# A change to a kernel

A Trainium2 kernel in raw Bass. Each change is traced through the code before it is run; then its result is given, and at the end why.

## The inputs

From the reference program:

~~~python
D_MODEL = 2048
BATCH = 1
SEQ = 512
DEPTH = 1
N_MIXERS = 3
HEAD_DIM = 64
N_HEADS = D_MODEL // HEAD_DIM
BRANCH = N_HEADS * HEAD_DIM
N_KV_A = N_HEADS // 8
KV_A = N_KV_A * HEAD_DIM
WINDOW = 128
BLOCK = 128
NORM_EPS = 1e-6
NEG = -1e30
A_COLS = BRANCH + 2 * KV_A + BRANCH
B_COLS = 4 * BRANCH
C_COLS = 4 * BRANCH + N_HEADS
DEPTH_2 = 2
MEM_TOKENS = 256
EPS = 1e-6
ROPE_THETA = 10000.0
Q_BLOCK = 128
MLA_HEADS = D_MODEL // 256
QK_NOPE_DIM = 128
QK_ROPE_DIM = 64
QK_HEAD_DIM = QK_NOPE_DIM + QK_ROPE_DIM
V_HEAD_DIM = 128
Q_LORA_RANK = D_MODEL // 4
KV_LORA_RANK = D_MODEL // 8
MLA_WIDTH = MLA_HEADS * V_HEAD_DIM
CONV_WIDTH = D_MODEL // 4
CONV_K = 3
MEM_HEADS = 4
MEM_HEAD_DIM = D_MODEL // 16
MEM_WIDTH = MEM_HEADS * MEM_HEAD_DIM
MIX_WIDTH = MLA_WIDTH + CONV_WIDTH + MEM_WIDTH
IN_SPLITS = (Q_LORA_RANK, KV_LORA_RANK, QK_ROPE_DIM, CONV_WIDTH, CONV_WIDTH, CONV_WIDTH, MEM_WIDTH, MIX_WIDTH)
_drawn_inputs = setup_inputs
def setup_inputs(seed=0):
    out = dict(first_inputs(seed))
    for name, value in second_inputs(seed + 1).items():
        if name != "x":
            out[name + "_2"] = value
    return out
def setup_inputs(seed=0):
    import zlib
    import numpy as np
    out = dict(_drawn_inputs(seed))
    spreads = {}
    factors = {'q_norm_g_2': 8.0, 'kv_norm_g_2': 8.0, 'mem_norm_g_2': 8.0, 'post_norm_g_2': 3.068}
    for name, (base, spread) in spreads.items():
        noise = np.random.default_rng([zlib.crc32(name.encode()), seed]).standard_normal(out[name].shape)
        drawn = base * np.exp(spread * noise) if base else spread * noise
        out[name] = __import__('jax').numpy.asarray(drawn.astype(out[name].dtype))
    for name, factor in factors.items():
        out[name] = (out[name] * factor).astype(out[name].dtype)
    return out
~~~

## The kernel

This version passes the check below. Parts that the changes do not touch are left out, as marked.

~~~python
def build(nc, xT, memT, mem, pos, gains, gain_row, sinks, consts, window, w1, w2, out):
    from contextlib import ExitStack
    import numpy as np
    import concourse.bass as bass
    from concourse import mybir
    F32, F32R, I32 = mybir.dt.float32, mybir.dt.float32r, mybir.dt.int32
    ACT = mybir.ActivationFunctionType
    ALU = mybir.AluOpType
    AX = mybir.AxisListType
    P = 128
    D, S, MEM = 2048, 512, 256
    KT, TB, MB = D // P, S // P, MEM // P
    EPS = 1e-6
    CW = KT * P
    HD, PAIRS, KVH = 64, 16, 4
    HALVES = (slice(0, HD), slice(HD, 2 * HD))
    PAIR1 = 4
    N1 = PAIR1 + 2 * PAIRS
    LAYERS, MLA, MH, CT = 2, 8, 4, 4
    WO, MEMORY, QL, KVL, KPE, CONV, QM, HEAD = 0, 16, 25, 29, 31, 32, 44, 48
    N2 = HEAD + 3 * MLA
    KEYS, VALUES, MVT = (1, 3, 5, 7), (8, 0, 2, 4, 6), (4, 3, 3, 3, 3)
# ... lines 23 to 32 left out
    IDENT, ONES, SLOPE, FREQ, PHASE, SIGN, C_COLS = 0, 128, 256, 288, 289, 290, 291
# ... lines 34 to 40 left out
    def chunk1(p, i=0):
        new = isinstance(i, int) and i == 0 and p < 2
        return Chunk(i * 2 + p, p % 2, i + p // 2, i + p // 2, None if new else 2)
    def chunk2(l, p, i=0, stride=0):
        slot = p % 2
# ... lines 46 to 54 left out
    FIRST = (slice(0, 512), slice(512, 1024), slice(1024, 2048))
# ... lines 56 to 59 left out
    ODD = KT // 2
# ... lines 61 to 70 left out
        slot = w % XR
# ... lines 72 to 75 left out
    with ctx:
        free = [(nc.sbuf_base + 63) // 64 * 64]
        def sb(name, cols, dt=F32, at=None):
# ... lines 79 to 82 left out
        raw = [sb(f"raw{s}", CW) for s in range(2)]
        hi = [sb(f"hi{s}", CW, F32R) for s in range(2)]
        lo = [sb(f"lo{s}", CW, F32R) for s in range(2)]
        h_hi, h_lo = sb("h_hi", KT * S, F32R), sb("h_lo", KT * S, F32R)
# ... lines 87 to 93 left out
        cst = sb("cst", C_COLS)
        gn = sb("gn", GL + LAYERS * GN)
        snk = sb("snk", 2 * PAIRS)
        cs = sb("cs", S)
        zt = sb("zt", S, at=free[0])
# ... lines 99 to 102 left out
        r_x, qt, r_h = sqacc, dg, g[:, (KT - 1) * S:KT * S]
# ... lines 104 to 106 left out
        k_hi_all, vall = sb("k_hi_all", KVH * S, F32R, at=m1), sb("vall", TB * 256, at=m1 + 8192)
        win = sb("win", TB * 256, at=m1 + 12288)
        angle, posi = sb("angle", 3 * S, at=m0), sb("posi", S, I32, at=m0 + 12288)
        turns, memrow1 = sb("turns", S, I32, at=m0 + 14336), sb("memrow1", D, at=m1 + 2048)
        memrow0, sqx = sb("memrow0", D, at=a0 + 8192), sb("sqx", 4 * S, at=a0)
        kt = sb("kt", 2 * S, at=a0)
# ... lines 113 to 118 left out
        k_lo_all = sb("k_lo_all", 2 * S, F32R, at=a0 + 11264)
# ... lines 120 to 134 left out
        ss, r_rows = st[:, 56:58], st[:, 58:62]
        ssq, tot = st[:, 80:96], st[:, 96:100]
        r_sq, r_scale, r_minus = (st[:, 64 + 4 * i:68 + 4 * i] for i in range(3))
        acc = [ctx.enter_context(nc.psum_tensor(f"acc{s}", [P, 512], F32)) for s in range(2)]
        ov = [ctx.enter_context(nc.psum_tensor(f"ov{s}", [P, 512], F32)) for s in range(2)]
        sc = ctx.enter_context(nc.psum_tensor("sc", [P, 2048], F32))
        def bank(b, n=512, off=0):
            return sc[:, 512 * b + off:512 * b + off + n]
        def tile(t, n=S):
            return slice(t * n, (t + 1) * n) if isinstance(t, int) else bass.ds(t * n, n)
# ... lines 145 to 149 left out
        def wait_row(engine, cg, b):
            if b < TB - 1:
                engine.wait_ge(row_done, cg * (TB - 1) + b + 1)
            else:
                engine.wait_ge(chunk_done, chunk2(LAYERS, cg * TB + b).n + 1)
        def col(c):
            return slice(c, c + 1) if isinstance(c, int) else bass.ds(c, 1)
        def sem(name):
            return ctx.enter_context(nc.semaphore(name))
# ... lines 159 to 165 stand in the diff
        waited = sem("waited")
        hi_done, lo_done, chunk_done = sem("hi_done"), sem("lo_done"), sem("chunk_done")
        evacuated = [sem("evacuated0"), sem("evacuated1")]
        squared, added, sums_done, ms_done, rs_done = (
            sem(n) for n in ("squared", "added", "sums_done", "ms_done", "rs_done"))
        x_squared, x_added = sem("x_squared"), sem("x_added")
        diag_done, r_done, norm_link, half_set = (sem(n) for n in ("diag_done", "r_done", "norm_link", "half_set"))
        h_hi_done, h_even, h_odd, h_done = (sem(n) for n in ("h_hi_done", "h_even", "h_odd", "h_done"))
        y_hi_done, y_done, h_half_read = sem("y_hi_done"), sem("y_done"), sem("h_half_read")
        mem_ss, r_mem_done = sem("mem_ss"), sem("r_mem_done")
        m_normed, m_hi_done, m_done, mk_in = (sem(n) for n in ("m_normed", "m_hi_done", "m_done", "mk_in"))
        scaled, x_new = sem("scaled"), sem("x_new")
        row_done, row_squared, row_scaled, row_link, row_ready = (
            sem(n) for n in ("row_done", "row_squared", "row_scaled", "row_link", "row_ready"))
        x_turned, post_row_in = sem("x_turned"), sem("post_row_in")
        rope_link, angle_done, sin_done, r_x_in = sem("rope_link"), sem("angle_done"), sem("sin_done"), sem("r_x_in")
        k_hi_in, k_lo_in, q_hi_done, q_split, sg_done = (sem(n) for n in ("k_hi_in", "k_lo_in", "q_hi_done", "q_split", "sg_done"))
        kcur_pad, kcur_done, vcur_done, v_in = sem("kcur_pad"), sem("kcur_done"), sem("vcur_done"), sem("v_in")
        scores1, soft1_link, shift1, exp1, probs1 = (
            sem(n) for n in ("scores1", "soft1_link", "shift1", "exp1", "probs1"))
        turned1, pt1_act, pt1_dve, values1, tanh1, y1 = (
            sem(n) for n in ("turned1", "pt1_act", "pt1_dve", "values1", "tanh1", "y1"))
        lat_normed, lat_hi_done, lat_done = sem("lat_normed"), sem("lat_hi_done"), sem("lat_done")
        kr_link, kr_hi_done, conv_link, u_pad = (sem(n) for n in ("kr_link", "kr_hi_done", "conv_link", "u_pad"))
        scores_m, soft_m_link, shift_m, exp_m, probs_m, turned_m, ptm_done, values_m, om_done = (
            sem(n) for n in ("scores_m", "soft_m_link", "shift_m", "exp_m", "probs_m", "turned_m", "ptm_done", "values_m", "om_done"))
        qk_hi_done, rot_link, qr_hi_done, qk_done, v_done = (sem(n) for n in ("qk_hi_done", "rot_link", "qr_hi_done", "qk_done", "v_done"))
        v_first_lo, v_second_hi, v_second_lo = sem("v_first_lo"), sem("v_second_hi"), sem("v_second_lo")
        scores2, soft2_link, shift2, exp2, probs2 = (sem(n) for n in ("scores2", "soft2_link", "shift2", "exp2", "probs2"))
        turned2, pt2_act, pt2_dve, values2, tanh2, gate_b, y_a, y_b = (
            sem(n) for n in ("turned2", "pt2_act", "pt2_dve", "values2", "tanh2", "gate_b", "y_a", "y_b"))
        pe_from_one, dve_from_one = (scores1, values1, values2), (y1, om_done, y_a)
        block = ctx.enter_context(nc.Block())
        @block.sync
        def _(sp):
            sp.dma_start(gn[:, :], gains).then_inc(gains_in, 16)
            def load(c, src, width=CW):
                if c.back is not None:
                    sp.wait_ge(lo_done, c.n + (1 - c.back))
                sp.dma_start(raw[c.slot][:, 0:width], src).then_inc(loaded[c.slot], 16)
# ... lines 206 to 230 stand in the diff
            for l in range(LAYERS):
                def load2(p, i=0, stride=0, width=CW):
                    c = chunk2(l, p, i, stride)
                    load(c, w2[:, bass.ds(c.n - N1, 1), 0:width], width)
                with sp.Fori(0, MEMORY // 2) as i:
                    for p in range(2):
                        load2(p, i, 2)
                for n, width in enumerate(MW):
# ... lines 239 to 251 left out
            for n in range(2 * TB):
                part = tile(n, D // 2)
                sp.wait_ge(row_ready, n + 1)
                sp.dma_start(out[:, part], g[:, part]).then_inc(out_stored, 16)
            sp.wait_ge(out_stored, 2 * TB * 16)
        @block.gpsimd
        def _(pool):
            def settle():
                pool.sem_inc(waited, 1)
            def add_square(to, no, slot):
                pool.wait_ge(squared, no + 1)
                pool.wait_ge(added, no + 2)
                pool.tensor_tensor(to[:, :], to[:, :], sq[:, tile(slot)], ALU.add).then_inc(added, 1)
            def add_first_squares(to, no):
                pool.wait_ge(squared, no + 2)
                pool.tensor_tensor(to[:, :], sq[:, 0:S], sq[:, S:2 * S], ALU.add).then_inc(added, 2)
# ... lines 268 to 278 left out
            pool.wait_ge(x_added, ODD + 1)
# ... lines 280 to 284 left out
            pool.wait_ge(k_lo_in, 2)
# ... lines 286 to 288 left out
            with pool.Fori(0, KVH // 2) as n:
                for j in range(2):
                    with pool.Fori(0, PAIRS // KVH) as m:
# ... lines 292 to 294 left out
                        pool.tensor_copy(k_hi[:, P:P + S], k_hi_all[:, tile(n * 2 + j)]).then_inc(kcur_done, 1)
                        for done, half_ in enumerate(HALVES):
                            pool.wait_ge(kcur_done, i * 3 + done + 1)
                            settle()
                            pool.tensor_copy(k_lo[half_, P:P + S], k_lo_all[HALVES[j], tile(n)]).then_inc(kcur_done, 1)
# ... lines 300 to 322 left out
            pool.wait_ge(stored, LAYERS * 16 * ODD)
# ... lines 324 to 331 left out
        def _(pe):
            def begin(c):
                pe.wait_ge(lo_done, c.n + 1)
                if c.back is not None:
                    pe.wait_ge(evacuated[c.slot], c.accs)
# ... lines 337 to 341 left out
            def k_tile(c, k, x_hi, x_lo, first, last):
                w, x = tile(k, P), tile(k)
                return passes(acc[c.slot][:, :], hi[c.slot][:, w], lo[c.slot][:, w], x_hi[:, x], x_lo[:, x], first, last)
            def features_low_last(c, x_hi, x_lo):
                pe.wait_ge(hi_done, c.n + 1)
                if c.back is not None:
                    pe.wait_ge(evacuated[c.slot], c.accs)
                w_hi, w_lo, to = hi[c.slot], lo[c.slot], acc[c.slot][:, :]
                for k in range(KT):
                    pe.matmul(to, w_hi[:, tile(k, P)], x_hi[:, tile(k)], start=k == 0, stop=False)
                    pe.matmul(to, w_hi[:, tile(k, P)], x_lo[:, tile(k)], start=False, stop=False)
                pe.wait_ge(lo_done, c.n + 1)
                for k in range(KT):
                    ins = pe.matmul(to, w_lo[:, tile(k, P)], x_hi[:, tile(k)], start=False, stop=k == KT - 1)
                ins.then_inc(chunk_done, 1)
            def features(c, x_hi, x_lo, meanwhile=(), last_reader=False):
                begin(c)
                for k in range(KT):
                    for pause, other in meanwhile:
                        if k == pause:
                            other()
                    ins = k_tile(c, k, x_hi, x_lo, k == 0, k == KT - 1)
# ... lines 364 to 378 stand in the diff
                begin(c)
                for k in range(ahead):
                    pe.wait_ge(h_done, before + (k + 1))
                    k_tile(c, k, h_hi, h_lo, k == 0, False)
                begin(d)
                for k in range(ahead - behind):
                    k_tile(d, k, h_hi, h_lo, k == 0, False)
                for k in range(ahead, KT):
                    pe.wait_ge(h_done, before + (k + 1))
                    ins = k_tile(c, k, h_hi, h_lo, False, k == KT - 1)
                    if k == KT - 1:
                        ins.then_inc(chunk_done, 1)
# ... lines 391 to 393 left out
                ins.then_inc(chunk_done, 1)
            def rows(c, at, tiles, to, x_hi, x_lo, n, meanwhile=()):
                pe.wait_ge(lo_done, c.n + 1)
                cols = CW // tiles
                for b in range(n // P):
                    for pause, other in meanwhile:
                        if b == pause:
                            other()
                    for j in range(tiles):
                        w, x = tile(j, cols), slice((at + j) * n + b * P, (at + j) * n + (b + 1) * P)
# ... lines 404 to 409 stand in the diff
                    ins = pe.matmul(ov[0][:, b:b + 1], of[:, tile(b, P)], ones[:, 0:1], start=True, stop=True)
                ins.then_inc(sums_done, 1)
            def spread(no, to, n=S, diag=dg):
                pe.wait_ge(diag_done, no + 1)
# ... lines 414 to 425 stand in the diff
                for b in range(TB):
                    for par in range(2):
                        to = bank(2 * par + b // 2, 256, b % 2 * 256)
                        q, k = tile(par * TB + b, P), slice(b * P, b * P + 256)
                        pe.matmul(to, q1[:, q], k_hi[:, k], start=True, stop=False)
                        ins = pe.matmul(to, q1[:, q], k_lo[:, k], start=False, stop=True)
                ins.then_inc(scores1, 1)
            def turn_first(i):
# ... lines 434 to 442 left out
            def values_first(i):
# ... lines 444 to 447 left out
                for kb in range(TB):
                    n = 256 if kb < TB - 1 else P
                    for par, rows_ in enumerate(HALVES):
                        src = kb * 512 + par * 256
                        ins = pe.matmul(ov[par][rows_, kb * P:kb * P + n], vcur[:, kb * P + par * HD:kb * P + (par + 1) * HD],
                                        pt1[:, src:src + n], start=kb == 0, stop=kb == TB - 1, skip_group_check=True)
                ins.then_inc(values1, 1)
            def pair(i, first):
                features(chunk1(PAIR1, i), h_hi, h_lo,
# ... lines 457 to 463 stand in the diff
                scores_first(B)
            pair(0, True)
            with pe.Fori(1, A) as i:
                pair(i, False)
            features(q_a, h_hi, h_lo, meanwhile=[(9, lambda: turn_first(A - 1))])
            values_first(A - 1)
            features(q_b, h_hi, h_lo, meanwhile=[(3, lambda: scores_first(A))])
            features(z_a, h_hi, h_lo, meanwhile=[(8, lambda: turn_first(A)), (12, last_scores)])
# ... lines 472 to 478 left out
            def features_behind_y(l, p, before, last_values):
                c, d, lag = chunk2(l, p), chunk2(l, p + 1), KT // 2
                begin(c)
                for k in range(KT):
# ... lines 483 to 486 left out
                    if k == KT - 1:
                        ins.then_inc(chunk_done, 1)
                    if k == lag:
                        pe.wait_ge(hi_done, d.n + 1)
                        pe.wait_ge(evacuated[d.slot], d.accs)
# ... lines 492 to 495 left out
                pe.wait_ge(lo_done, d.n + 1)
                for k in range(KT):
                    ins = low(d, k, k == KT - 1)
                ins.then_inc(chunk_done, 1)
# ... lines 500 to 504 left out
            for l in range(LAYERS):
                out_product(l)
                def memory_keys(c, to, pause=0, meanwhile=None):
                    ch = chunk2(l, MEMORY + KEYS[c])
                    pe.wait_ge(lo_done, ch.n + 1)
# ... lines 510 to 514 left out
                    ins.then_inc(chunk_done, 1)
                def memory_values(c):
                    ch = chunk2(l, MEMORY + VALUES[c])
                    first, last = VALUES[c] == min(VALUES), VALUES[c] == max(VALUES)
                    pe.wait_ge(lo_done, ch.n + 1)
# ... lines 520 to 525 left out
                    ins.then_inc(chunk_done, 1)
                pe.wait_ge(m_done, l * ODD + ODD)
# ... lines 528 to 553 left out
                def scores_mem(c):
                    ch = chunk2(l, QM + c)
# ... lines 556 to 577 left out
                for c in range(1, MH):
                    features(chunk2(l, QM + c), h_hi, h_lo,
                             meanwhile=([(2, first_scores)] if c == 1 else []) + [(10 if c == 1 else 8, lambda: turn_mem(c - 1))])
# ... lines 581 to 627 left out
                def head(i, j, first=False, last=False):
# ... lines 629 to 638 left out
                    if not first:
                        ins.then_inc(chunk_done, 1)
                        values_head(no - 1, i if j == 1 else i - 1, 1 - j)
                    features(chunk2(l, HEAD + 3 * j + 1, i, 6), h_hi, h_lo,
                             meanwhile=[(2, lambda: turn_mem(MH - 1)), (6, end_of_memory)] if first else [])
# ... lines 644 to 665 left out
            for cg in range(CG - 1):
                for kg in range(4):
                    c = chunk2(LAYERS, cg * 4 + kg)
                    pe.wait_ge(lo_done, c.n + 1)
                    for b in range(TB):
                        if cg == 0 and kg == 0:
                            if b == 0 or b == 2:
                                d = chunk2(LAYERS, b // 2)
                                pe.wait_ge(evacuated[d.slot], d.accs)
# ... lines 675 to 684 left out
                    ins.then_inc(chunk_done, 1)
            cg = CG - 1
            for kg in range(2):
                pe.wait_ge(lo_done, chunk2(LAYERS, cg * 4 + kg).n + 1)
# ... lines 689 to 693 left out
                ins.then_inc(chunk_done, 1)
            for b, kg in ((0, 2), (1, 2), (0, 3), (1, 3), (2, 2), (2, 3), (3, 2), (3, 3)):
                if b == 0:
                    pe.wait_ge(lo_done, chunk2(LAYERS, cg * 4 + kg).n + 1)
                ins = row_products(cg, kg, b)
                if b == TB - 1:
                    ins.then_inc(chunk_done, 1)
# ... lines 701 to 703 left out
        def _(act):
            def split(c, width=CW):
                act.wait_ge(loaded[c.slot], (c.uses + 1) * 16)
                if c.back is not None:
                    act.wait_ge(chunk_done, c.n + (1 - c.back))
                act.activation(hi[c.slot][:, 0:width], raw[c.slot][:, 0:width], ACT.Copy).then_inc(hi_done, 1)
            def multiplied(c):
                act.wait_ge(chunk_done, c.n + 1)
            def square(src, no, slot):
                act.wait_ge(added, no + 1)
                act.activation(sq[:, tile(slot)], src, ACT.Square).then_inc(squared, 1)
            def y_hi_tile(t):
# ... lines 716 to 724 stand in the diff
                        act.wait_ge(x_added, w - 1)
                    act.activation(sqx[:, tile(w % 2, 2 * S)], g[:, tile(w, 2 * S)], ACT.Square).then_inc(x_squared, 1)
            def x_hi(part):
# ... lines 728 to 752 stand in the diff
                act.wait_ge(evacuated[chunk1(c).slot], 2)
                for j in range(2):
                    for half_ in range(2):
                        ins = act.activation(k_hi_all[HALVES[half_], tile(2 * c + j)], kt[HALVES[j], tile(c)], ACT.Copy)
                ins.then_inc(k_hi_in, 1)
            multiplied(chunk1(3))
            for b in range(TB):
                ins = act.activation(vall[:, tile(b, 256)], bank(b, 256), ACT.Copy, scale=r_rows[:, b:b + 1])
            ins.then_inc(v_in, 1)
            def turned_first(i, values_count):
                act.wait_ge(turned1, i + 1)
                act.wait_ge(values1, values_count)
                for b in range(2):
                    act.activation(pt1[:, tile(b)], bank(b), ACT.Copy).then_inc(pt1_act, 1)
            def q_hi(i, qc):
                act.wait_ge(evacuated[qc.slot], qc.accs + 1)
# ... lines 769 to 775 left out
                    act.activation(prob1[:, tile(n, 256)], prob1[:, tile(n, 256)], ACT.Exp,
                                   bias=nm[:, n:n + 1], accum_out=ls[:, n:n + 1])
                act.activation(es, es, ACT.Exp).then_inc(exp1, 1)
            def tanh_first(i, zc, first=False):
                act.wait_ge(evacuated[zc.slot], zc.accs + 1)
                if not first:
                    act.wait_ge(sg_done, i)
                act.activation(tz, zt[:, :], ACT.Tanh, scale=0.5).then_inc(tanh1, 1)
# ... lines 784 to 790 stand in the diff
                exps_first(i)
                tanh_first(i, zc, first)
            pair(0, True)
            act.wait_ge(r_done, 2)
            act.activation(r_mem[:, :], ov[1][:, 0:MEM], ACT.Copy).then_inc(r_mem_done, 1)
            with act.Fori(1, A) as i:
                pair(i, False)
            split(q_b)
# ... lines 799 to 826 left out
            act.wait_ge(chunk_done, N1)
# ... lines 828 to 831 left out
            def output_tile(l, t, slot, c, nxt, width=CW):
# ... lines 833 to 836 left out
                act.activation(g[:, tile(t)], acc[c.slot][:, :], ACT.Copy).then_inc(evacuated[c.slot], 1)
            def m_hi_pair(l, w):
                act.wait_ge(m_normed, l * KT + (w * 2 + 2))
                act.activation(m_hi[:, tile(w)], area[:, tile(w)], ACT.Copy).then_inc(m_hi_done, 1)
# ... lines 841 to 851 left out
            for l in range(LAYERS):
                output(l)
                split(chunk2(l, MEMORY + 1), MW[1])
                act.wait_ge(m_done, l * ODD + ODD)
# ... lines 856 to 931 left out
                for c in range(MH):
                    ch = chunk2(l, QM + c)
# ... lines 934 to 945 left out
                def head(i, j, first=False, last=False):
# ... lines 947 to 980 left out
                    for b in range(TB):
                        act.activation(pt_hi[:, :].rearrange("p (k q) -> p k q", k=TB)[:, :, tile(b, P)],
                                       bank(b).rearrange("p (k q) -> p k q", k=TB), ACT.Copy).then_inc(pt2_act, 1)
                    if not last:
                        split(chunk2(l, HEAD + 3 * j + 4, i, 6))
                    act.wait_ge(evacuated[gb.slot], gb.accs + 1)
# ... lines 987 to 1011 left out
        def _(dve):
            def split(c, width=CW):
                dve.wait_ge(hi_done, c.n + 1)
                dve.tensor_tensor(lo[c.slot][:, 0:width], raw[c.slot][:, 0:width], hi[c.slot][:, 0:width].bitcast(F32),
                                  ALU.subtract).then_inc(lo_done, 1)
            class Links:
                def __init__(self, sem_, start):
                    self.sem, self.start, self.n = sem_, start, 0
                def then(self, ins):
                    self.n += 1
                    ins.then_inc(self.sem, 1)
                    dve.wait_ge(self.sem, self.start + self.n)
# ... lines 1024 to 1033 left out
            def norm(no, link, features_, sums_, n=TB, diag=dg):
                dve.tensor_scalar(ms[:, 0:n], sums_, 1.0 / features_, EPS, ALU.mult, ALU.add).then_inc(ms_done, 1)
                newton(no, link, n)
                diagonal(n, diag)
            def token_norm(no, link, count, features_):
                dve.wait_ge(sums_done, count)
                norm(no, link, features_, ov[0][:, 0:TB])
            def latent_norm(no, link, count, features_):
                dve.wait_ge(sums_done, count)
                link.then(dve.tensor_tensor(nt, ov[0][:, 0:TB], r_sq, ALU.mult))
                dve.tensor_scalar(ms, nt, 1.0 / features_, EPS, ALU.mult, ALU.add).then_inc(ms_done, 1)
                newton(no, link)
                link.then(dve.tensor_tensor(r, r, r_rows, ALU.mult))
                diagonal()
            def norm_links(l, which):
                return Links(norm_link, l * 21 + (8, 12, 17, 23, 29)[which - 2])
            def normed(to, src, gain, r_b):
                return dve.scalar_tensor_tensor(to, src, gain, r_b, ALU.mult, ALU.mult)
# ... lines 1052 to 1065 stand in the diff
                    dve.scalar_tensor_tensor(h_lo[:, tile(t)], g[:, tile(t)], gn[:, col(PRE1 + t)], h_hi[:, tile(t)].bitcast(F32),
                                             ALU.mult, ALU.subtract).then_inc((h_even, h_odd)[t % 2], 1)
            def add_x_squares(pairs):
                for w in pairs:
                    dve.wait_ge(x_squared, w + 1)
                    if w > 1:
# ... lines 1072 to 1092 stand in the diff
            rope.then(dve.tensor_copy(ang, posi[:, :]))
            rope.then(dve.tensor_scalar(ang, ang, cst[:, FREQ:FREQ + 1], None, ALU.mult))
            rope.then(dve.tensor_scalar(turns[:, :], ang, 1 / TWO_PI, None, ALU.mult))
            rope.then(dve.tensor_copy(kf, turns[:, :]))
            for part in (TURN_A, TURN_B, TURN_C):
                rope.then(dve.scalar_tensor_tensor(ang, kf, -part, ang, ALU.mult, ALU.add))
            rope.then(dve.tensor_scalar(ang, ang, cst[:, PHASE:PHASE + 1], None, ALU.add))
            for op, past, turn in ((ALU.is_gt, PI, -TWO_PI), (ALU.is_lt, -PI, TWO_PI)):
                rope.then(dve.tensor_scalar(tmp, ang, past, turn, op, ALU.mult))
# ... lines 1102 to 1129 stand in the diff
                for par in range(2):
                    half_ = tile(par, 1024)
                    ins = dve.scalar_tensor_tensor(prob1[:, half_], win[:, :], cst[:, col(i * 2 + (SLOPE + par))], sc[:, half_],
                                                   ALU.mult, ALU.add)
                link.then(ins)
                link.then(dve.tensor_reduce(mx, prob1[:, :].rearrange("p (n k) -> p n k", n=2 * TB), AX.X, ALU.max))
                sinks_ = [snk[:, col(i * 2 + par)] for par in range(2)]
                for par in range(2):
                    ins = dve.tensor_scalar(mx[:, tile(par, TB)], mx[:, tile(par, TB)], sinks_[par], None, ALU.max)
# ... lines 1139 to 1158 left out
            def turned_first(i):
                dve.wait_ge(turned1, i + 1)
                for b in range(2, TB):
                    dve.tensor_copy(pt1[:, tile(b)], bank(b)).then_inc(pt1_dve, 1)
            def q(i, qc):
                dve.wait_ge(chunk_done, qc.n + 1)
                dve.scalar_tensor_tensor(qt[:, :], acc[qc.slot][:, :], HD ** -0.5, r_x[:, :], ALU.mult, ALU.mult)\
                    .then_inc(evacuated[qc.slot], 1)
                dve.wait_ge(q_hi_done, i + 1)
                for par, half_ in enumerate(HALVES):
                    ins = dve.tensor_tensor(q1[HALVES[1 - par], tile(par)], qt[half_, :], q1[half_, tile(par)].bitcast(F32),
                                            ALU.subtract)
                ins.then_inc(q_split, 1)
            def gate_first(i, zc, meanwhile=None):
                dve.wait_ge(chunk_done, zc.n + 1)
                dve.tensor_tensor(zt[:, :], acc[zc.slot][:, :], r_x[:, :], ALU.mult).then_inc(evacuated[zc.slot], 1)
                if meanwhile is not None:
                    meanwhile()
                dve.wait_ge(tanh1, i + 1)
                dve.scalar_tensor_tensor(sg, tz, 1.0, zt[:, :], ALU.add, ALU.mult).then_inc(sg_done, 1)
# ... lines 1179 to 1185 stand in the diff
                    y_first(i - 1)
                split(chunk1(PAIR1 + 2, i))
                softmax_first(i)
                gate_first(i, zc)
            def y_lo_tile(t, count):
                dve.wait_ge(y_hi_done, count)
                dve.tensor_tensor(h_lo[:, tile(t)], g[:, tile(t)], h_hi[:, tile(t)].bitcast(F32),
                                  ALU.subtract).then_inc(y_done, 1)
            dve.wait_ge(window_in, 32)
# ... lines 1195 to 1226 left out
            def m_lo_pair(l, w):
                dve.wait_ge(m_hi_done, l * ODD + (w + 1))
                dve.tensor_tensor(m_lo[:, tile(w)], area[:, tile(w)], m_hi[:, tile(w)].bitcast(F32),
                                  ALU.subtract).then_inc(m_done, 1)
# ... lines 1231 to 1245 left out
            def x_scaled(t, l):
                normed(g[:, tile(t)], g[:, tile(t)], gn[:, col(l * KT + (t + POST))], bank(0)).then_inc(scaled, 1)
            for l in range(LAYERS):
                output(l)
                split(chunk2(l, MEMORY + 1), MW[1])
                for c in (chunk2(l, QL), chunk2(l, QL + 1)):
                    dve.wait_ge(evacuated[c.slot], c.accs)
                token_norm(norm_no(l, POSTN), norm_links(l, POSTN), l * 4 + 2, D)
                split(chunk2(l, MEMORY + 2), MW[2])
                dve.wait_ge(r_done, norm_no(l, POSTN) + 1)
# ... lines 1256 to 1260 left out
                def h_low(t):
                    dve.wait_ge(h_hi_done, l * KT + (KT + t + 1))
                    dve.scalar_tensor_tensor(h_lo[:, tile(t)], g[:, tile(t)], gn[:, col(l * GN + (GL + PRE + t))],
                                             h_hi[:, tile(t)].bitcast(F32), ALU.mult, ALU.subtract).then_inc(h_done, 1)
# ... lines 1265 to 1283 left out
                first = chunk2(l, QL)
# ... lines 1285 to 1475 left out
            def turn_x(c, a):
                dve.wait_ge(x_last_in[c], 16)
                from_ = x_piece[c % 2][32 * a:32 * a + 32, :].rearrange("p (t b q i) -> p t b q i", t=4, b=TB, q=4)
                for q in range(4):
                    to = x_rows[32 * q:32 * q + 32, :].rearrange("p (b t a j) -> p t b a j", b=TB, t=KT, a=4)
                    dve.transpose(to[:, 4 * c:4 * c + 4, :, a, :], from_[:, :, :, q, :]).then_inc(x_turned, 1)
            def scale_rows(cg, b):
                dve.wait_ge(row_squared, cg * TB + b + 1)
                part = row_part(b, cg)
# ... lines 1485 to 1497 left out
            for b in range(TB):
# ... lines 1499 to 1508 left out
                for n in range(2):
                    part = tile(2 * b + n, D // 2)
                    dve.scalar_tensor_tensor(g[:, part], g[:, part], r[:, one], x_rows[:, part], ALU.mult, ALU.add)\
                        .then_inc(row_ready, 1)
def kernel(**inputs):
# ... lines 1514 to 1517 left out
    P, D, S, MEM, KT = 128, 2048, 512, 256, 16
# ... lines 1519 to 1533 left out
    tiles = []
# ... lines 1535 to 1538 left out
    w1 = np.stack(keys + wide(wi[:, 2304:2560], 8) + [chunk(t) for t in tiles], axis=1)
    w2 = [chunk(a["w_out_a"][0][:, P * c:P * (c + 1)]) for c in range(16)]
    for l in range(2):
# ... lines 1542 to 1549 left out
        tiles = [col(wi, P * c) for c in range(6)] + [swapped(wi[:, 768:832])]
# ... lines 1551 to 1578 left out
        np.eye(P, dtype=np.float32), np.ones((P, P), np.float32), np.broadcast_to(slopes, (P, 32)),
# ... lines 1580 to 1601 left out
~~~

## The check

Each version is built for the chip and then run in the instruction-level simulator with its race detector on. The run must end, and the outputs must be finite and agree with the reference within bounds. A version can fail by a data race, a semaphore race, a deadlock, NaN or inf, wrong values, a read of memory that it has not written, or a refusal by the build. The simulator fills memory that was never written with NaN and refuses most reads of bytes that still belong to an earlier tile.

## Change 1, to the kernel above

~~~diff
--- before.py
+++ after.py
@@ -159,7 +159,8 @@
         loaded = [sem("loaded0"), sem("loaded1")]
         consts_in, pos_in, gains_in, window_in = (sem(f"{n}_in") for n in ("consts", "pos", "gains", "window"))
         x_in = [sem(f"x_in{c}") for c in range(len(X_PARTS))]
-        first_in, hi_first, lo_first = [sem("first_in0"), sem("first_in1")], sem("hi_first"), sem("lo_first")
+        first_in = [[sem(f"first_in{s}{n}") for n in range(2)] for s in range(2)]
+        hi_first, lo_first = ([sem(f"{n}0"), sem(f"{n}1")] for n in ("hi_first", "lo_first"))
         memrows_in, memory_in, residual_in = sem("memrows_in"), sem("memory_in"), [sem(f"residual_in{n}") for n in range(XR)]
         x_last_in = [sem(f"x_last_in{c}") for c in range(4)]
         x_stored, stored, out_stored = sem("x_stored"), sem("residual_stored"), sem("out_stored")
@@ -206,25 +207,27 @@
             def load_x(c):
                 part = slice(X_PARTS[c].start * S, X_PARTS[c].stop * S)
                 sp.dma_start(g[:, part], xT[:, part]).then_inc(x_in[c], 16)
-            def load_first(n):
-                sp.dma_start(raw[0][:, FIRST[n]], w1[:, 0, FIRST[n]]).then_inc((first_in + loaded[0:1])[n], 16)
-            load_first(0)
+            def load_first(s, n):
+                sp.dma_start(raw[s][:, FIRST[n]], w1[:, s, FIRST[n]]).then_inc((first_in[s] + loaded[s:s + 1])[n], 16)
+            load_first(0, 0)
             load_x(0)
             load_x(1)
-            load_first(1)
+            load_first(1, 0)
+            load_first(0, 1)
             load_x(2)
-            load_first(2)
+            load_first(1, 1)
+            load_first(0, 2)
             load_x(3)
+            load_first(1, 2)
             load_x(4)
-            load(chunk1(1), w1[:, 1, :])
             sp.dma_start(posi[:, :], pos.partition_broadcast(P)).then_inc(pos_in, 16)
             sp.dma_start(cst[:, :], consts).then_inc(consts_in, 16)
             load(chunk1(2), w1[:, 2, :])
+            load(chunk1(3), w1[:, 3, :])
             sp.dma_start(snk[:, :], sinks.partition_broadcast(P)).then_inc(window_in, 16)
             sp.dma_start(win[:, :], window).then_inc(window_in, 16)
             sp.dma_start(memrow0[:, :], mem[:, 0, :]).then_inc(memrows_in, 16)
             sp.dma_start(memrow1[:, :], mem[:, 1, :]).then_inc(memrows_in, 16)
-            load(chunk1(3), w1[:, 3, :])
             with sp.Fori(2, N1 // 2) as i:
                 for j in range(2):
                     load(chunk1(j, i), w1[:, bass.ds(i * 2 + j, 1), :])
@@ -364,15 +367,24 @@
                     if last_reader and k == KT // 2 - 1:
                         ins.then_inc(h_half_read, 1)
                 ins.then_inc(chunk_done, 1)
-            def features_first(c):
-                for k in range(KT):
+            def features_first():
+                c, d, lag = chunk1(0), chunk1(1), 4
+                def wait_piece(ch, k):
                     for n, part in enumerate(FIRST[:2]):
                         if k * P == part.start:
-                            pe.wait_ge(lo_first, n + 1)
+                            pe.wait_ge(lo_first[ch.slot], n + 1)
                     if k * P == FIRST[2].start:
-                        pe.wait_ge(lo_done, c.n + 1)
-                    pe.wait_ge((h_even, h_odd)[k % 2], k // 2 + 1)
-                    ins = k_tile(c, k, h_hi, h_lo, k == 0, k == KT - 1)
+                        pe.wait_ge(lo_done, ch.n + 1)
+                for k in range(KT + lag):
+                    if k < KT:
+                        wait_piece(c, k)
+                        pe.wait_ge((h_even, h_odd)[k % 2], k // 2 + 1)
+                        ins = k_tile(c, k, h_hi, h_lo, k == 0, k == KT - 1)
+                        if k == KT - 1:
+                            ins.then_inc(chunk_done, 1)
+                    if k >= lag:
+                        wait_piece(d, k - lag)
+                        ins = k_tile(d, k - lag, h_hi, h_lo, k == lag, k == KT + lag - 1)
                 ins.then_inc(chunk_done, 1)
             def features_behind_x(c, d, before):
                 ahead, behind = KT // 2, 3
@@ -404,6 +416,24 @@
                         ins = passes(to(b), hi[c.slot][:, w], lo[c.slot][:, w], x_hi[:, x], x_lo[:, x],
                                      at + j == 0, at + j == KT - 1, True)
                 ins.then_inc(chunk_done, 1)
+            def rows_low_last(c, tiles, to, x_hi, x_lo, n, meanwhile):
+                pe.wait_ge(hi_done, c.n + 1)
+                cols = CW // tiles
+                for low_ in range(2):
+                    if low_:
+                        pe.wait_ge(lo_done, c.n + 1)
+                    for b in range(n // P):
+                        for pause, other in meanwhile:
+                            if (low_, b) == pause:
+                                other()
+                        for j in range(tiles):
+                            w, x = tile(j, cols), slice(j * n + b * P, j * n + (b + 1) * P)
+                            if low_:
+                                ins = pe.matmul(to(b), x_hi[:, x], lo[c.slot][:, w], start=False, stop=False)
+                            else:
+                                pe.matmul(to(b), x_hi[:, x], hi[c.slot][:, w], start=j == 0, stop=False)
+                                pe.matmul(to(b), x_lo[:, x], hi[c.slot][:, w], start=False, stop=False)
+                ins.then_inc(chunk_done, 1)
             def sums(count_on, squares, of=sqacc):
                 pe.wait_ge(count_on, squares)
                 for b in range(TB):
@@ -414,12 +444,13 @@
                 pe.matmul(to, ones, diag[:, 0:n], start=True, stop=True).then_inc(r_done, 1)
             for s in pe_from_one:
                 pe.sem_inc(s, 1)
-            features_first(chunk1(0))
-            features_low_last(chunk1(1), h_hi, h_lo)
-            rows(chunk1(2), 0, KT // 2, lambda b: bank(b, 256), h_hi, h_lo, S)
-            pe.wait_ge(consts_in, 16)
-            rows(chunk1(3), KT // 2, KT // 2, lambda b: bank(b, 256), h_hi, h_lo, S,
-                 ((1, lambda: sums(x_added, ODD + 1)), (3, lambda: spread(0, ov[0][:, :]))))
+            def first_sums():
+                pe.wait_ge(consts_in, 16)
+                sums(x_added, ODD + 1)
+            features_first()
+            rows_low_last(chunk1(2), KT // 2, lambda b: bank(b, 256), h_hi, h_lo, S,
+                          (((0, 2), first_sums), ((1, 2), lambda: spread(0, ov[0][:, :]))))
+            rows(chunk1(3), KT // 2, KT // 2, lambda b: bank(b, 256), h_hi, h_lo, S)
             def scores_first(i):
                 pe.wait_ge(q_split, i + 1)
                 pe.wait_ge(kcur_done, i * 3 + 3)
@@ -457,7 +488,7 @@
                          meanwhile=[(9, (lambda: spread(1, ov[1][:, 0:MEM], MEM, zt)) if first else lambda: turn_first(i - 1))])
                 if not first:
                     values_first(i - 1)
-                features(chunk1(PAIR1 + 1, i), h_hi, h_lo, meanwhile=[(4 if first else 3, lambda: scores_first(i))])
+                features(chunk1(PAIR1 + 1, i), h_hi, h_lo, meanwhile=[(6 if first else 3, lambda: scores_first(i))])
             def last_scores():
                 pe.wait_ge(pt1_act, A * 2 + 2)
                 pe.wait_ge(pt1_dve, A * 2 + 2)
@@ -716,9 +747,10 @@
                 act.activation(h_hi[:, tile(t)], g[:, tile(t)], ACT.Copy).then_inc(y_hi_done, 1)
             act.wait_ge(gains_in, 16)
             act.activation(r_rows[:, 0:1], gn[:, 0:1], ACT.Copy)
-            def split_first(n):
-                act.wait_ge((first_in + loaded[0:1])[n], 16)
-                act.activation(hi[0][:, FIRST[n]], raw[0][:, FIRST[n]], ACT.Copy).then_inc(hi_first if n < 2 else hi_done, 1)
+            def split_first(s, n):
+                act.wait_ge((first_in[s] + loaded[s:s + 1])[n], 16)
+                act.activation(hi[s][:, FIRST[n]], raw[s][:, FIRST[n]], ACT.Copy)\
+                    .then_inc(hi_first[s] if n < 2 else hi_done, 1)
             def x_squares(*pairs):
                 for w in pairs:
                     if w >= 2:
@@ -728,25 +760,25 @@
                 act.wait_ge(x_in[X_PARTS.index(part)], 16)
                 for t in range(part.start, part.stop):
                     act.activation(h_hi[:, tile(t)], g[:, tile(t)], ACT.Copy, scale=gn[:, col(PRE1 + t)]).then_inc(h_hi_done, 1)
-            split_first(0)
+            split_first(0, 0)
             x_hi(X_PARTS[0])
             x_hi(X_PARTS[1])
-            split_first(1)
+            split_first(1, 0)
+            split_first(0, 1)
             x_hi(X_PARTS[2])
-            split_first(2)
+            split_first(1, 1)
+            split_first(0, 2)
             x_hi(X_PARTS[3])
+            split_first(1, 2)
             x_hi(X_PARTS[4])
-            split(chunk1(1))
             x_squares(0, 1, 2, 3)
             split(chunk1(2))
             x_squares(4, 5, 6, 7)
+            split(chunk1(3))
             act.wait_ge(memrows_in, 32)
             for b, rows_ in enumerate((memrow0, memrow1)):
                 ins = act.activation(rows_[:, :], rows_[:, :], ACT.Square, accum_out=ss[:, b:b + 1])
             ins.then_inc(mem_ss, 1)
-            split(chunk1(3))
-            act.wait_ge(angle_done, 1)
-            act.activation(angle[:, 0:S], angle[:, 0:S], ACT.Sin).then_inc(sin_done, 1)
             act.wait_ge(mem_ss, 1)
             split(chunk1(PAIR1))
             for c in range(2):
@@ -784,7 +816,10 @@
             def pair(i, first):
                 qc, zc = chunk1(PAIR1, i), chunk1(PAIR1 + 1, i)
                 split(zc)
-                if not first:
+                if first:
+                    act.wait_ge(angle_done, 1)
+                    act.activation(angle[:, 0:S], angle[:, 0:S], ACT.Sin).then_inc(sin_done, 1)
+                else:
                     turned_first(i - 1, i)
                 q_hi(i, qc)
                 split(chunk1(PAIR1 + 2, i))
@@ -1052,14 +1087,14 @@
             for m in dve_from_one:
                 dve.sem_inc(m, 1)
             dve.wait_ge(gains_in, 16)
-            def split_first(n):
+            def split_first(s, n):
                 if n < 2:
-                    dve.wait_ge(hi_first, n + 1)
+                    dve.wait_ge(hi_first[s], n + 1)
                 else:
-                    dve.wait_ge(hi_done, 1)
+                    dve.wait_ge(hi_done, s + 1)
                 part = FIRST[n]
-                dve.tensor_tensor(lo[0][:, part], raw[0][:, part], hi[0][:, part].bitcast(F32),
-                                  ALU.subtract).then_inc(lo_first if n < 2 else lo_done, 1)
+                dve.tensor_tensor(lo[s][:, part], raw[s][:, part], hi[s][:, part].bitcast(F32),
+                                  ALU.subtract).then_inc(lo_first[s] if n < 2 else lo_done, 1)
             def x_lo(part):
                 for t in range(part.start, part.stop):
                     dve.wait_ge(h_hi_done, t + 1)
@@ -1072,21 +1107,42 @@
                         dve.wait_ge(x_added, w)
                     a = sqx[:, 0:2 * S] if w == 1 else sq[:, :]
                     dve.tensor_tensor(sq[:, :], a, sqx[:, tile(w % 2, 2 * S)], ALU.add).then_inc(x_added, 2 if w == 1 else 1)
-            split_first(0)
+            split_first(0, 0)
             x_lo(X_PARTS[0])
             x_lo(X_PARTS[1])
-            split_first(1)
+            split_first(1, 0)
+            split_first(0, 1)
             x_lo(X_PARTS[2])
-            split_first(2)
+            split_first(1, 1)
+            split_first(0, 2)
             x_lo(X_PARTS[3])
+            split_first(1, 2)
             x_lo(X_PARTS[4])
-            split(chunk1(1))
-            add_x_squares((1, 2, 3))
-            split(chunk1(2))
-            add_x_squares((4, 5, 6, 7))
+            add_x_squares((1, 2, 3, 4, 5, 6, 7))
             dve.wait_ge(x_added, ODD)
             dve.tensor_tensor(sqacc[:, :], sq[:, 0:S], sq[:, S:2 * S], ALU.add).then_inc(x_added, 1)
+            split(chunk1(2))
             dve.wait_ge(consts_in, 16)
+            token_norm(0, Links(norm_link, 0), 1, D)
+            dve.tensor_copy(r_rows, r)
+            split(chunk1(3))
+            dve.wait_ge(r_done, 1)
+            dve.tensor_copy(r_x[:, :], ov[0][:, :]).then_inc(r_x_in, 1)
+            dve.wait_ge(r_x_in, 1)
+            for c in range(2):
+                ch = chunk1(c)
+                dve.wait_ge(chunk_done, ch.n + 1)
+                dve.tensor_tensor(kt[:, tile(c)], acc[ch.slot][:, :], r_x[:, :], ALU.mult)\
+                    .then_inc(evacuated[ch.slot], 2)
+            split(chunk1(PAIR1))
+            dve.wait_ge(mem_ss, 1)
+            norm(1, Links(norm_link, 4), D, ss, MB, zt)
+            for c in range(2):
+                dve.wait_ge(k_hi_in, c + 1)
+                for j, half_ in enumerate(HALVES):
+                    ins = dve.tensor_tensor(k_lo_all[half_, tile(c)], kt[half_, tile(c)],
+                                            k_hi_all[half_, tile(2 * c + j)].bitcast(F32), ALU.subtract)
+                ins.then_inc(k_lo_in, 1)
             ang, kf, tmp = (angle[:, tile(n)] for n in range(3))
             rope = Links(rope_link, 0)
             dve.wait_ge(pos_in, 16)
@@ -1102,28 +1158,9 @@
                 rope.then(dve.tensor_tensor(ang, ang, tmp, ALU.add))
             below_pi = float(np.nextafter(np.float32(np.pi), np.float32(0)))
             dve.tensor_scalar(ang, ang, below_pi, -below_pi, ALU.min, ALU.max).then_inc(angle_done, 1)
-            split(chunk1(3))
-            dve.wait_ge(sin_done, 1)
-            rope.then(dve.tensor_scalar(cs[:, :], ang, cst[:, SIGN:SIGN + 1], None, ALU.mult))
-            token_norm(0, Links(norm_link, 0), 1, D)
-            dve.tensor_copy(r_rows, r)
-            dve.wait_ge(mem_ss, 1)
-            norm(1, Links(norm_link, 4), D, ss, MB, zt)
-            dve.wait_ge(r_done, 1)
-            dve.tensor_copy(r_x[:, :], ov[0][:, :]).then_inc(r_x_in, 1)
-            dve.wait_ge(r_x_in, 1)
-            for c in range(2):
-                ch = chunk1(c)
-                dve.wait_ge(chunk_done, ch.n + 1)
-                dve.tensor_tensor(kt[:, tile(c)], acc[ch.slot][:, :], r_x[:, :], ALU.mult)\
-                    .then_inc(evacuated[ch.slot], 2)
-            split(chunk1(PAIR1))
-            for c in range(2):
-                dve.wait_ge(k_hi_in, c + 1)
-                for j, half_ in enumerate(HALVES):
-                    ins = dve.tensor_tensor(k_lo_all[half_, tile(c)], kt[half_, tile(c)],
-                                            k_hi_all[half_, tile(2 * c + j)].bitcast(F32), ALU.subtract)
-                ins.then_inc(k_lo_in, 1)
+            def rope_end():
+                dve.wait_ge(sin_done, 1)
+                rope.then(dve.tensor_scalar(cs[:, :], ang, cst[:, SIGN:SIGN + 1], None, ALU.mult))
             def softmax_first(i, meanwhile=None):
                 link = Links(soft1_link, i * 5)
                 dve.wait_ge(scores1, i + 2)
@@ -1179,7 +1216,9 @@
             def pair(i, first):
                 zc = chunk1(PAIR1 + 1, i)
                 split(zc)
-                if not first:
+                if first:
+                    rope_end()
+                else:
                     turned_first(i - 1)
                 q(i, chunk1(PAIR1, i))
                 if not first:
~~~

### Trace

1. Hunks in order.
   - Semaphores: `first_in` becomes 2x2, and `hi_first`/`lo_first` become one per slot.
   - SP: chunk 1 arrives in three pieces in `raw[1]`; the load of chunk 3 moves ahead of `snk`, `win` and the memrows.
   - PE: `features_first` interleaves chunk 0 (`acc[0]`) and chunk 1 (`acc[1]`) with lag 4.
   - PE: new `rows_low_last` handles chunk 2 into `sc` banks 0-3, with sums and spread inside it. Chunk 3 uses plain `rows`. The first scores move from pause 4 to 6.
   - ACT: piecewise splits for both slots; split(3) comes before the memrow squares; `Sin` moves into `pair(0)`.
   - DVE: piecewise splits; all square adds are together; norm 0, `r_x`, `kt`, norm 1 and `k_lo_all` now precede the rope angle; `cs` is made by `rope_end` in `pair(0)`.

2. Does each piece have its own semaphore and the right threshold? `(first_in[s] + loaded[s:s + 1])[n]` gives first_in[s][0], first_in[s][1], loaded[s]. Each receives 16 from one DMA, and ACT waits for 16 on the same expression. chunk1(1) has slot 1 and no back chunk, so it matches s=1. chunk1(3) later waits for loaded[1] at 32, and load(3) supplies the second 16. The counts match.

3. Are `hi_done` and `lo_done` still in chunk order? ACT gives split_first(0,2) then (1,2), so hi_done is 1, 2; DVE waits for `s + 1`. DVE gives lo_done 1, 2 in the same order. For pieces 0 and 1, hi_first[s] and lo_first[s] reach 1, 2. Splits 2, 3, 4 then give 3, 4, 5 on both engines. Nothing is skipped.

4. `features_first` by hand.
   - k=0: lo_first[0]>=1, h_even>=1, c tile 0 with start.
   - k=4: lo_first[0]>=2 for c, then d tile 0 waits for lo_first[1]>=1 and starts because k == lag.
   - k=8: c waits for lo_done>=1, and d tile 4 waits for lo_first[1]>=2.
   - k=12: d tile 8 waits for lo_done>=2.
   - k=15: c stops and chunk_done becomes 1.
   - k=19: d tile 15 stops and chunk_done becomes 2.
   
   Every h tile used by d was awaited four trips earlier by c. Two open groups would be harmful in one bank, as the Trainium skill's PSUM page says of first_mm. Here they are in acc[0] and acc[1], separate full-bank tensors, so the suspicion closes.

5. Can reuse of slot 0 or 1 race? load(2) waits for lo_done>=1 and load(3) for lo_done>=2, so raw has been read. ACT split(2) waits for chunk_done>=1 and split(3) for >=2. Chunk 0's last matmul carries the first increment and no later chunk 0 matmul exists. DVE writes `lo[0]` for chunk 2 only after hi_done>=3, behind the same wait. Closed.

6. `rows_low_last`: cols = 2048/8 = 256. Each output is 128x256 in bank b. For b=0, j=0 starts; the other high passes accumulate, and the low pass adds x_hi by lo with start False. It waits for hi_done 3, then lo_done 3. The final stop is False because `rows(chunk1(3), KT // 2, ...)` continues the same accumulation and stops at at+j=15. Each bank has one start, so no other group clears its bits. The three products are hi-hi, lo-hi and hi-lo. The sums and spread inside write `ov[0]`, a different bank. chunk_done becomes 3.

7. Do the embedded sums deadlock? At (0,2) PE waits for consts_in and x_added>=8+1. DVE reaches that after pairs 1 to 7: 2, then 3..8, then `sqacc` gives 9. ACT's x_squares(4..7) sit behind split(2), which needs chunk_done>=1 and load(2). Chunk 0 needs only splits and x_lo that DVE issued before its adds. The (1,2) spread needs diag_done 1; DVE issues split(2) before token_norm, and token_norm needs sums_done 1 from (0,2). PE needs lo_done 3 between those points, which is already issued. No cycle.

8. The next segment. After norm 0, DVE split(3) needs hi_done 4; ACT split(3) needs chunk_done>=2 and pairs already squared. r_done 1 comes from the spread. `kt` waits for chunk_done 1 and 2. DVE split(4) needs hi_done 5, and ACT split(4) needs chunk_done>=3 and its own mem_ss. Memrow DMAs sit behind load(3), needing only lo_done>=2. No wait points back at norm 1. PE chunk 4 then needs lo_done 5 and evacuated[0]>=2; `kt` gives 2.

9. Aliases. `kt` is a0..a0+4096 bytes over `sqx` a0..a0+8192. All sqx reads by DVE precede x_added 8, awaited before kt, and ACT's writes were awaited through x_squared. `k_lo_all` at a0+11264 lies in `memrow0` (a0+8192..16384); DVE waits for mem_ss before norm 1, ahead of `k_lo_all`. ACT writes `k_hi_all` over `memrow1` after its own mem_ss wait. `r_x` is `sqacc`; PE read that for the sums before r_done. Closed.

10. Does norm 1 destroy something? It rewrites `r`, but `dve.tensor_copy(r_rows, r)` comes earlier. Its diagonal uses `zt`, not `dg`. ACT reads `r_rows` for `vall` after evacuated>=2, which DVE increments after that copy. norm_link starts 0 and 4 are used in the same order, as are ms_done and diag_done 1 then 2. The partner of ms_done/rs_done is in lines left out; the order of requests it sees is unchanged, and norm 1 still precedes k_lo_in 2.

11. The riskiest move: the angle calculation now follows `k_lo_in`, so Pool may copy to `k_hi` and `k_lo` while DVE writes `angle` at m0. Do they overlap? Their addresses stand in left-out lines, so no printed line shows an overlap. k_hi_all, vall and win are at m1; kt and k_lo_all at a0. For ACT and DVE users in pair 0, ACT q_hi waits for evacuated after DVE `q`, and `q` follows `rope_end`. DVE's prob1 write also follows it. These are ordered.

12. Does `Sin` cycle? ACT pair(0): split(5) needs chunk_done>=4, then angle_done from DVE, whose rope follows k_hi_in 2, already sent by ACT. DVE pair(0): split(5), then sin_done; ACT's Sin follows its own split(5). PE begins chunk 5 with lo_done 6, given before rope_end, and pauses at 6 for q_split. The rope chain keeps one `Links` object, so `cs` uses the next count. `cs` is completed through the link wait before `q`.

13. Weighing: thresholds, accumulation and slot reuse close. The riskiest new access is the late `angle` against Pool's new freedom after `k_lo_in`; later ACT/DVE users are closed by `rope_end` before `q`, while Pool's placement is unprinted. Four added semaphores are a small growth against the 256 on the core, of which some are reserved. The forecast is a pass.

Verdict before the run: it passes the check (chance of passing: 86 in 100).

### Result

The version passed the check. It also gave the right result on a Trainium2 chip.

## Why change 1 passed

A near version failed with a data race:

~~~text
RaceCondition: Single-core race (core 0)
WRITE(k_hi_all_75) without proper synchronization with prior op WRITE(memrow1_81) which is Activation instruction #35, but this WRITE is only synchronized with Activation instructions through #33.
Prior Instruction I-8055 : ACT Activation out=[dt.float32@memrow1_81_set:[[2048, 128], [1, 2048]], dt.float32@st_72_set+57:[[104, 128], [1, 1]]] in=[dt.float32@memrow1_81_set:[[2048, 128], [1, 2048]], 0, 1, 0] func=ActivationFunctionType.Square  update:S[mem_ss]++1
[cut]
~~~

From that version to this one:

~~~diff
--- before.py
+++ after.py
@@ -780,4 +780,5 @@
                 ins = act.activation(rows_[:, :], rows_[:, :], ACT.Square, accum_out=ss[:, b:b + 1])
             ins.then_inc(mem_ss, 1)
+            act.wait_ge(mem_ss, 1)
             split(chunk1(PAIR1))
             for c in range(2):
~~~

The weakest place is the `memrow1` storage. `memrow1` covers m1+2048 to m1+10240, and `k_hi_all` covers m1 to m1+8192. ACT squares the memory rows in place and later writes `k_hi_all` over them, so ACT's own earlier write must be awaited.

Before the change, DVE did `dve.wait_ge(mem_ss, 1)` ahead of `kt`, so ACT's wait on `evacuated[...]` also covered the squares. The change moves that DVE wait after `kt` and moves ACT's `split(chunk1(3))` ahead of the squares. The `evacuated` count then says nothing about them. Only ACT's own `act.wait_ge(mem_ss, 1)`, before `split(chunk1(PAIR1))`, orders them. It stands in the earlier kernel too, where the DVE wait gave the same order.

The near version lacks exactly that line. Its message names the `memrow1` write, Activation #35 (the Square that updates `mem_ss`), against a write of `k_hi_all` synchronized only through #33. That #33 is `split(chunk1(3))`, which DVE awaits through `hi_done` before `kt`, is likely. The checker's rule, from the message, is that a write over aliased bytes needs a synchronized order even after the same engine's earlier write, on an engine such as ACT.

The trace in hindsight. The forecast was right. Step 9 decided it: "ACT writes `k_hi_all` over `memrow1` after its own mem_ss wait", which is the line the near version lacks. It did not note that moving the DVE `mem_ss` wait behind `kt` had made this line indispensable; step 13 ranked `angle` as riskiest instead. Step 11 (the placement of `k_hi` and `k_lo` against `angle`) and part of step 10 (the partner of `ms_done`) rested on left-out lines. The pass settles both for the simulator, and the chip run gave the right result.

To carry over. When a reorder moves one engine's wait past the increment that another engine relies on, recheck every aliased buffer that this wait covered indirectly, including an engine's own earlier writes.
